# A change to a kernel

A Trainium2 kernel in Tile. Each change is traced through the code before it is run; then its result is given, and at the end why.

## The inputs

From the reference program:

~~~python
D_MODEL = 2048
BATCH = 1
SEQ = 256
DEPTH = 1
GRID_W = 64
CTX_LEN = 256
GLA_HEADS = 4
GLA_DK = 128
GLA_DV = 256
GLA_KEY_WIDTH = GLA_HEADS * GLA_DK
GLA_VAL_WIDTH = GLA_HEADS * GLA_DV
GATE_RANK = 16
GATE_TAU = 16.0
CHUNK = 64
FOURIER_GROUPS = 4
FOURIER_GROUP_DIM = 256
FOURIER_WIDTH = FOURIER_GROUPS * FOURIER_GROUP_DIM
N_BRANCHES = 2
D_FF = 4 * D_MODEL
N_MOD = 6
EPS = 1e-6
POS_TEMP = 10000.0
IN_SPLIT_WIDTHS = (GLA_KEY_WIDTH, GLA_KEY_WIDTH, GLA_VAL_WIDTH, GLA_VAL_WIDTH,
                   GATE_RANK, GATE_RANK, FOURIER_WIDTH, N_BRANCHES * D_MODEL)
IN_WIDTH = (2 * GLA_KEY_WIDTH + 2 * GLA_VAL_WIDTH + 2 * GATE_RANK
            + FOURIER_WIDTH + N_BRANCHES * D_MODEL)
HEAD_DIM = 128
D_MIX = D_MODEL
W_A = 6 * HEAD_DIM
W_B = 6 * HEAD_DIM
N_POOL_GROUPS = 4
POOL_WINDOWS = (2, 4, 8, 16)
G_C = HEAD_DIM
W_C = N_POOL_GROUPS * G_C
D_IN_TOT = 3 * W_A + 2 * W_B + W_C
K_SHORT = 3
K_CONFORMER = 31
K_FFN = 3
D_FF_2 = 5632
RMS_EPS = 1e-6
def setup_inputs(seed=0):
    out = dict(first_inputs(seed))
    for name, value in second_inputs(seed + 1).items():
        if name != "x":
            out[name + "_2"] = value
    return out
def setup_inputs(seed=0):
    import zlib
    import numpy as np
    out = dict(_drawn_inputs(seed))
    spreads = {}
    factors = {'ctx': 3.048,
     'c_ctx': 4.659,
     'norm1_g': 2.803,
     'b_lr_f': 7.175,
     'b_lr_b': 8.0,
     'gla_norm_g': 7.379,
     'conv_b_bias_2': 5.937,
     'ln_b_bias_2': 8.0,
     'conv_ffn_bias_2': 6.973,
     'norm2_g': 4.602}
    for name, (base, spread) in spreads.items():
        noise = np.random.default_rng([zlib.crc32(name.encode()), seed]).standard_normal(out[name].shape)
        drawn = base * np.exp(spread * noise) if base else spread * noise
        out[name] = __import__('jax').numpy.asarray(drawn.astype(out[name].dtype))
    for name, factor in factors.items():
        out[name] = (out[name] * factor).astype(out[name].dtype)
    return out
~~~

## The kernel

This version passes the check below. Parts that the changes do not touch are left out, as marked.

~~~python
from collections import deque
from contextlib import ExitStack
import numpy as np
import concourse.bass as bass
import concourse.tile as tile
from concourse import mybir
F32 = mybir.dt.float32
F32R = mybir.dt.float32r
I32 = mybir.dt.int32
AF = mybir.ActivationFunctionType
ALU = mybir.AluOpType
PSUM = bass.MemoryType.PSUM
P = 128
D = 2048
T = 256
KT = D // P
H = 4
DK = 128
DV = 256
RANK = 16
CH = 64
FG = 4
D_FF = 8192
D_FF2 = 5632
W_A = 768
N_MLP = D_FF // P
# ... lines 27 to 32 stand in the diff
    ("norm1_g", 16), ("norm2_g", 16), ("final_norm_g", 16), ("norm_mix_pre_2", 16),
    ("norm_mix_post_2", 16), ("norm_ffn_pre_2", 16), ("norm_ffn_post_2", 16),
    ("b_mod", 96), ("b_lr_f", 4), ("b_lr_b", 4), ("gla_norm_g", 2),
    ("conv_a_w_2", 18), ("conv_b_w_2", 186), ("conv_b_bias_2", 6), ("ln_b_gain_2", 6),
    ("ln_b_bias_2", 6), ("pool_scale_2", 4), ("conv_ffn_w_2", 264), ("conv_ffn_bias_2", 88),
]:
    VEC[_name] = (_off, _cnt)
    _off += _cnt
NV = _off
class Builder:
    def __init__(self, tc, I, out, dbg=None):
        self.tc, self.nc, self.I, self.out = tc, tc.nc, I, out
        self.todo = deque()
        self.nxt = 32
        self.V, self.A, self.PE = tc.nc.vector, tc.nc.scalar, tc.nc.tensor
    def vec(self, name, i=0, n=1):
        o, c = VEC[name]
        return self.vecs[:, o + i : o + i + n]
    def tt(self, out, a, b, op):
        self.V.tensor_tensor(out=out, in0=a, in1=b, op=op)
    def stt(self, out, a, s, b, op0, op1):
        self.V.scalar_tensor_tensor(out=out, in0=a, scalar=s, in1=b, op0=op0, op1=op1)
    def act(self, out, in_, func, **kw):
# ... lines 56 to 63 stand in the diff
        hi = self.wp.tile([P, 1024], F32R, tag="hi", bufs=4, name="hi")
        lo = self.wp.tile([P, 1024], F32R, tag="lo", bufs=4, name="lo")
        self.act(hi[:, :n], raw[:, :n], AF.Copy)
        self.tt(lo[:, :n], raw[:, :n], hi[:, :n], ALU.subtract)
        return hi, lo
    def block(self, ps, hi, lo, c0, m, pk, start, stop):
        self.mm(ps[:m, :512], hi[:, c0 : c0 + m], pk, start, False)
        self.mm(ps[:m, :256], lo[:, c0 : c0 + m], pk[:, :256], False, stop)
    def linear(self, ps, src, kts, pack, start=True, stop=True, m=P):
        n = len(kts)
        per = 1024 // m
        pieces = -(-n // per)
        done = 0
        for pc in range(pieces):
            cnt = -(-(n - done) // (pieces - pc))
            hi, lo = self.split(src[:, done * m : (done + cnt) * m], cnt * m)
            for b in range(cnt):
                i = done + b
                self.block(ps, hi, lo, b * m, m, pack(kts[i]), start and i == 0, stop and i == n - 1)
            done += cnt
    def linear_k(self, dst, src, nt, kpp, pack):
        npc = src.shape[0]
        for pc in range(npc):
            hi, lo = self.split(src[pc], kpp * nt * P)
            for kk in range(kpp):
                kt = pc * kpp + kk
                for n in range(nt):
                    for banks, pk in zip(dst, pack):
                        self.block(banks[n], hi, lo, (kk * nt + n) * P, P, pk(kt),
                                   kt == 0, kt == npc * kpp - 1)
    def evac(self, out, ps, scale=None, m=P, w=256):
        t = self.tmp.tile([P, w], F32, tag="t", bufs=3, name="ev")
        if scale is None:
            self.act(t[:m], ps[:m, 256:512], AF.Copy)
            self.tt(out, ps[:m, :256], t[:m], ALU.add)
        else:
            if isinstance(scale, float):
                self.act(t[:m], ps[:m, 256:512], AF.Copy, scale=scale)
            else:
                self.act(t[:m], ps[:m, 256:512], AF.Identity, scale=scale)
            self.stt(out, ps[:m, :256], scale, t[:m], ALU.mult, ALU.add)
    def pack(self, pk, src):
        self.act(pk[:, :256], src, AF.Copy)
        self.tt(pk[:, 256:512], src, pk[:, :256], ALU.subtract)
    def pack_scaled(self, pk, src, s):
        self.act(pk[:, :256], src, AF.Identity, scale=s)
        self.stt(pk[:, 256:512], src, s, pk[:, :256].bitcast(F32), ALU.mult, ALU.subtract)
    def colsum(self, ps, col, sqs):
        n = len(sqs)
        for j in range(2):
            for i, s in enumerate(sqs):
                self.mm(ps[:, col + j : col + j + 1], s[:, j * P : (j + 1) * P], self.ones[:, 0:1],
                        i == 0, i == n - 1)
    def rs(self, ps, n, eps, w=2):
        s = self.tmp.tile([P, 8], F32, tag="rs", bufs=4, name="rs")
        self.act(s[:, :w], ps, AF.Sqrt, scale=1.0 / n, bias=self.eps[eps])
        r = self.tmp.tile([P, 8], F32, tag="rr", bufs=4, name="rr")
        self.V.reciprocal(out=r[:, :w], in_=s[:, :w])
        return r
    def bcast(self, out_ps, r, c0=0, n=2):
        for j in range(n):
            dg = self.tmp.tile([P, P], F32, tag="dg", bufs=2, name="dg")
            self.V.tensor_scalar(out=dg, in0=self.ident, scalar1=r[:, c0 + j : c0 + j + 1], scalar2=None,
                                 op0=ALU.mult)
            self.mm(out_ps[:, j * P : (j + 1) * P], self.ones, dg, True, True)
    def bcast_sb(self, r, name, c0=0):
        ps = self.bank("bc", "ms")
        self.bcast(ps, r, c0)
        rb = self.rbp.tile([P, T], F32, tag=name, bufs=1, name=name)
        self.act(rb, ps[:, :T], AF.Copy)
        return rb
    def mod_tile(self, ti):
        acc = self.macc
        for hf in range(2):
            raw = self.wp.tile([P, 1024], F32, tag="raw", bufs=5, name="wm")
            self.nc.sync.dma_start(raw, self.I["w_modt"][ti - 32, :, hf * 1024 : (hf + 1) * 1024])
            self.stt_acc(raw, raw, self.cb[:, hf * 1024 : (hf + 1) * 1024], acc[:, hf, ti - 32 : ti - 31])
    def stt_acc(self, out, a, b, acc):
        self.V.scalar_tensor_tensor(out=out, in0=a, scalar=1.0, in1=b, op0=ALU.mult, op1=ALU.mult,
                                    accum_out=acc)
    def mod_next(self, n, limit):
        for _ in range(n):
            if self.nxt < limit:
                self.mod_tile(self.nxt)
                self.nxt += 1
    def mod_finish(self, which):
        a = (which - 2) * 16
        dst = self.mod[:, which * 16 : which * 16 + 16]
        self.tt(dst, self.macc[:, 0, a : a + 16], self.macc[:, 1, a : a + 16], ALU.add)
        self.tt(dst, dst, self.vec("b_mod", which * 16, 16), ALU.add)
    def build(self):
        with ExitStack() as es:
            tc, nc = self.tc, self.nc
            self.wp = es.enter_context(tc.tile_pool(name="wp", bufs=1))
            self.cp = es.enter_context(tc.tile_pool(name="cp", bufs=1))
# ... lines 159 to 168 stand in the diff
                with pool("sp") as self.gp:
                    self.start(cbp)
                with pool("gl") as self.gp:
                    self.latent()
                with pool("fp") as self.gp:
                    self.fourier()
                with pool("mp") as self.gp:
                    self.merge()
                    self.out_proj()
                with pool("lp") as self.gp:
                    self.mlp()
            with pool("xp") as self.gp:
# ... lines 181 to 194 left out
    def tick(self, n=1):
        for _ in range(n):
            if self.todo:
                self.todo.popleft()()
    def consts(self):
        nc, I, cp = self.nc, self.I, self.cp
        self.vecs = cp.tile([P, NV], F32, name="vecs")
        self.ident = cp.tile([P, P], F32, name="ident")
        self.ones = cp.tile([P, P], F32, name="ones")
        self.cc = cp.tile([P, KT, 2], F32, name="cc")
# ... lines 205 to 210 left out
        nc.scalar.dma_start(self.ident, I["ident"])
        self.V.memset(self.ones, 1.0)
# ... lines 213 to 215 left out
        self.V.memset(e[:, 0:1], 1e-6)
        self.V.memset(e[:, 1:2], 1e-5)
# ... lines 218 to 221 left out
    def load_c(self, pool, src, name):
        t = pool.tile([P, D], F32, name=name)
        self.nc.scalar.dma_start(t, self.I[src].to_broadcast([P, D]))
        self.act(t, t, AF.Silu)
        return t
    def add_pos(self, x, kt, n):
        if kt < 8:
            xr = x.rearrange("p k (r c) -> p k r c", c=64)
            pr = self.posr[:, kt : kt + n, :]
            for k in range(n):
                self.tt(xr[:, k], xr[:, k], pr[:, k, :].unsqueeze(2).to_broadcast([P, 4, 64]), ALU.add)
        else:
            xr = x.rearrange("p k (r c) -> p k r c", c=64)
            for r in range(4):
                self.tt(xr[:, :, r, :], xr[:, :, r, :], self.posc[:, kt - 8 : kt - 8 + n, :], ALU.add)
# ... lines 237 to 243 left out
    def start(self, cbp):
        nc, I, V, gp = self.nc, self.I, self.V, self.gp
        self.act(self.cc, self.cc, AF.Silu)
        cpk = gp.tile([P, KT, 4], F32R, name="cpk")
        self.act(cpk[:, :, 0:2], self.cc, AF.Copy)
        self.tt(cpk[:, :, 2:4], self.cc, cpk[:, :, 0:2], ALU.subtract)
# ... lines 250 to 253 left out
        self.cb = self.load_c(cbp, "c", "cb")
        ccb = self.load_c(gp, "c_ctx", "ccb")
        ps = self.bank("st", "ms")
        for kt in range(KT):
# ... lines 258 to 260 left out
            sq = gp.tile([P, 512], F32, tag="sq5", bufs=2, name="sq")
            self.act(sq, xs[i][:, k, :], AF.Square)
            for j in range(4):
                self.mm(ps[:, j : j + 1], sq[:, j * P : (j + 1) * P], self.ones[:, 0:1],
                        kt == 0 and j == 0, kt == KT - 1 and j == 3)
        r1 = self.rs(ps[:, :4], D, 1e-6, 4)
        pb = self.bank("bc", "ms")
        self.bcast(pb, r1, n=4)
        rb = gp.tile([P, 512], F32, name="rb1")
        self.act(rb, pb, AF.Copy)
        qk = [self.unit([P, 2048], name=f"qkk{i}") for i in range(2)]
        self.qkk = lambda h: qk[h // 2][:, (h % 2) * 768 : (h % 2) * 768 + 768]
        self.lr, self.wlr = qk[0][:64, 1536:2048], qk[1][:64, 1536:2048]
        vt = [self.unit([P, 4, 512], name=f"v{i}") for i in range(2)]
        self.v = lambda tt, c0, c1: vt[c0 // 512][:, tt, c0 % 512 : (c1 - 1) % 512 + 1]
        hs, HL = {}, []
# ... lines 277 to 290 stand in the diff
                    raw = self.wp.tile([P, 1024], F32, tag="raw", bufs=5, name="wmn")
                    nc.sync.dma_start(raw, src)
                for kk in range(per):
                    kt = pc * per + kk
                    c0 = kk * w
                    if split:
                        self.mm(pr[:4, :w], cpk[:, kt, :], hi[:, c0 : c0 + w], kt == 0, False)
# ... lines 298 to 314 stand in the diff
            self.tt(s1[:, ks, :], sacc[:, 0, ks, :], sacc[:, 1, ks, :], ALU.add)
            for j in range(2):
                self.tt(s1[:, ks, j], s1[:, ks, j], self.vec("b_mod", k0, nk), ALU.add)
                self.tt(a1[:, ks, j], pt[:, : 2 * nk].rearrange("p (q j) -> p q j", j=2)[:, :, j],
                        self.vec("b_mod", 16 + k0, nk), ALU.add)
                self.stt(a1[:, ks, j], a1[:, ks, j], 1.0, self.vec("norm1_g", k0, nk), ALU.add, ALU.mult)
            for kt in range(k0, k0 + nk):
                if kt % 2 == 0:
                    ht = self.unit([P, 2, 1024], F32R, f"hs{kt}")
                    hs[kt], hs[kt + 1] = ht[:, 0, :], ht[:, 1, :]
                for j in range(2):
# ... lines 326 to 332 stand in the diff
                HL.append(t)
                for k in range(4):
                    self.act(t[:, k, :].rearrange("p (a t) -> p a t", a=2),
                             hs[i * 4 + k].rearrange("p (a t) -> p a t", a=2)[:, :, 256:512], AF.Copy)
        self.HL = lambda kt: HL[kt // 4][:, kt % 4, :]
        nc.scalar.dma_start(self.wlr[0:16], I["w_lr_f"])
        nc.scalar.dma_start(self.wlr[32:48], I["w_lr_b"])
    def mod_pack(self, hi, lo, src, a, s, rb):
        t = self.tmp.tile([P, T], F32, tag="mp", bufs=2, name="mp")
        self.stt(t, src, a, rb, ALU.mult, ALU.mult)
        self.act(hi, t, AF.Identity, bias=s)
        self.stt(lo, t, s, hi.bitcast(F32), ALU.add, ALU.subtract)
    def accumulate(self, out, ps, first):
        if first:
            self.act(out, ps, AF.Copy)
        else:
            self.tt(out, out, ps, ALU.add)
    def shared(self, gi, k0, nk, hs):
        I = self.I
        npp = 1024 // (nk * P)
        def three(ps, hi, lo, c0, m, i):
            pk = hs[k0 + i]
            wh, wl = hi[:, c0 : c0 + m], lo[:, c0 : c0 + m]
            self.mm(ps[:m], wh, pk[:, :512], i == 0, False)
            self.mm(ps[:m], wh, pk[:, 512:], False, False)
            self.mm(ps[:m], wl, pk[:, :512], False, i == nk - 1)
        for pc in range(4 // npp):
            hi, lo = self.split(I[f"w_k{gi}"][pc], 1024)
            for nn in range(npp):
                ps = self.bank("k")
# ... lines 363 to 373 stand in the diff
                hi, lo = self.split(I[f"w_v{gi}"][nh, pc], 1024)
                for kk in range(2):
                    i = pc * 2 + kk
                    pk = hs[k0 + i]
                    wh, wl = hi[:, kk * 512 : (kk + 1) * 512], lo[:, kk * 512 : (kk + 1) * 512]
                    for tt in range(4):
                        o = (tt % 2) * P + (256 if tt < 2 else 0)
                        xh, xl = pk[:, o : o + P], pk[:, 512 + o : 512 + o + P]
# ... lines 382 to 387 stand in the diff
        I = self.I
        for n in range(4):
            ps = self.bank("q")
            self.linear(ps, I["w_q"][n], range(KT), self.HL)
            self.evac(self.qkk(n)[:, :256], ps, scale=float(DK) ** -0.5)
            self.mod_next(1, 80)
# ... lines 394 to 400 stand in the diff
            if n < 8:
                self.evac(self.g[:, n, :], ps)
            else:
# ... lines 404 to 538 stand in the diff
    def fourier(self):
        nc, I, gp = self.nc, self.I, self.gp
        tab = gp.tile([P, 2, 2, 256], F32, name="tab")
        nc.scalar.dma_start(tab, I["dft"])
        tp = gp.tile([P, 2, 2, 2, 256], F32R, name="tp")
        self.act(tp[:, :, :, 0, :], tab, AF.Copy)
        for hf in range(2):
            self.tt(tp[:, hf, :, 1, :], tab[:, hf], tp[:, hf, :, 0, :], ALU.subtract)
        self.yf = self.packs("yf", 2)
        for g in range(FG):
            Ah = [gp.tile([P, 512], F32R, tag=f"Ah{j}", bufs=1, name="Ah") for j in range(2)]
            Al = [gp.tile([P, 512], F32R, tag=f"Al{j}", bufs=1, name="Al") for j in range(2)]
            for j in range(2):
                ps = self.bank("f1")
                for i in range(2):
                    pk = self.uf(g * 2 + i)
                    uh, ul = pk[:, j * P : (j + 1) * P], pk[:, 256 + j * P : 256 + (j + 1) * P]
                    self.mm(ps, uh, tp[:, i, :, 0, :], i == 0, False)
                    self.mm(ps, uh, tp[:, i, :, 1, :], False, False)
                    self.mm(ps, ul, tp[:, i, :, 0, :], False, i == 1)
                self.act(Ah[j][:, :256], ps[:, :256], AF.Copy)
                self.act(Ah[j][:, 256:], ps[:, 256:], AF.Copy, scale=-1.0)
                self.tt(Al[j][:, :256], ps[:, :256], Ah[j][:, :256], ALU.subtract)
                self.stt(Al[j][:, 256:], ps[:, 256:], -1.0, Ah[j][:, 256:].bitcast(F32), ALU.mult, ALU.subtract)
            for i in range(2):
# ... lines 564 to 570 left out
                y = self.tmp.tile([P, T], F32, tag="ev2", bufs=2, name="y")
                self.evac(y, ps)
                self.pack(self.yf(g * 2 + i), y)
    def block_hl(self, ps, h, l, pk, start, stop):
        self.mm(ps, h, pk, start, False)
        self.mm(ps[:, :256], l, pk[:, :256], False, stop)
    def merge(self):
        I, gp, tmp = self.I, self.gp, self.tmp
        zp = self.packs("z")
        self.z = zp
        for n in range(KT):
            zs = []
            for b in range(2):
                ps = self.bank("gate")
                self.linear(ps, I["w_gate"][b * 16 + n], range(KT), self.HL)
# ... lines 586 to 592 left out
                self.tt(y, y, gt, ALU.mult)
                zs.append(y)
            z = gp.tile([P, T], F32, tag="zz", bufs=2, name="zz")
            self.tt(z, zs[0], zs[1], ALU.add)
# ... lines 597 to 599 left out
    def out_proj(self):
        I, gp, tmp = self.I, self.gp, self.tmp
        self.load_x()
        acc = gp.tile([P, T], F32, name="acc1")
        for n in range(KT):
            ps = self.bank("wo")
            self.linear(ps, I["w_out"][n], range(KT), self.z)
            u = tmp.tile([P, T], F32, tag="ev2", bufs=2, name="u")
            self.evac(u, ps, scale=self.mod[:, 32 + n : 33 + n])
            xs = self.x(n)
            self.tt(xs, xs, u, ALU.add)
            if n == 0:
                self.act(acc, xs, AF.Square)
            else:
                sq = tmp.tile([P, T], F32, tag="sq", bufs=2, name="sq")
                self.act(sq, xs, AF.Square)
                self.tt(acc, acc, sq, ALU.add)
# ... lines 617 to 620 left out
        self.stt(m[:, 64:80], m[:, 64:80], 1.0, self.vec("norm2_g", 0, 16), ALU.add, ALU.mult)
        ps = self.bank("st", "ms")
        self.colsum(ps, 0, [acc])
        rb = self.bcast_sb(self.rs(ps[:, :2], D, 1e-6), "rbl")
        self.h2 = self.packs("h2")
        for kt in range(KT):
            pk = self.h2(kt)
            self.mod_pack(pk[:, :256], pk[:, 256:512], self.x(kt), m[:, 64 + kt : 65 + kt], m[:, 48 + kt : 49 + kt], rb)
    def mlp(self):
        I, gp, tmp = self.I, self.gp, self.tmp
        accs = [gp.tile([P, T], F32, name=f"acc3{i}") for i in range(2)]
        g3, g4 = self.vec("final_norm_g", 0, 16), self.vec("norm_mix_pre_2", 0, 16)
        self.tt(self.g34, g3, g4, ALU.mult)
        hid = self.packs("hid", 8, gp, 2)
        for hf in range(2):
            def relu2(n, ps):
                s = tmp.tile([P, T], F32, tag="ev2", bufs=2, name="s")
                self.evac(s, ps)
                m = tmp.tile([P, T], F32, tag="sq", bufs=2, name="m")
                self.stt(m, s, 0.0, s, ALU.max, ALU.mult)
                self.pack(hid(n), m)
            n0 = 0
            if hf == 0:
                banks = [self.bank("mi") for _ in range(4)]
# ... lines 645 to 648 left out
            for n in range(n0, 32):
                ps = self.bank("mi")
                self.linear(ps, I["w_mi"][hf * 32 + n - 4], range(KT), self.h2)
# ... lines 652 to 654 left out
            if hf == 0:
# ... lines 656 to 659 left out
            for n in range(KT):
                ps = self.bank("mo")
                self.linear(ps, I["w_mo"][n, :, hf * 4096 : (hf + 1) * 4096], range(32), hid)
                u = tmp.tile([P, T], F32, tag="ev2", bufs=2, name="u")
                self.evac(u, ps, scale=self.mod[:, 80 + n : 81 + n])
                xs = self.x(n)
                self.tt(xs, xs, u, ALU.add)
                if hf == 1:
                    self.pack_scaled(self.M(n), xs, self.g34[:, n : n + 1])
                    for i in range(2):
                        kw = dict(scale=self.vec("final_norm_g", n)) if i else {}
                        if n == 0:
                            self.act(accs[i], xs, AF.Square, **kw)
                        else:
                            sq = tmp.tile([P, T], F32, tag="sq", bufs=2, name="sq")
                            self.act(sq, xs, AF.Square, **kw)
                            self.tt(accs[i], accs[i], sq, ALU.add)
        st = self.bank("st", "ms")
        self.colsum(st, 0, [accs[0]])
        self.colsum(st, 2, [accs[1]])
        r3 = self.rs(st[:, :2], D, 1e-6)
        s4 = tmp.tile([P, 2], F32, tag="s4", bufs=1, name="s4")
        self.tt(s4, r3[:, :2], r3[:, :2], ALU.mult)
        self.tt(s4, s4, st[:, 2:4], ALU.mult)
        r4 = self.rs(s4, D, 1e-6)
        r34 = tmp.tile([P, 2], F32, tag="r34", bufs=1, name="r34")
        self.tt(r34, r3[:, :2], r4[:, :2], ALU.mult)
        self.rb34 = self.bcast_sb(r34, "rbl")
        self.rb3 = self.bcast_sb(r3, "rbc")
    def mix_in(self):
        nc, I, V, gp, tmp = self.nc, self.I, self.V, self.gp, self.tmp
        self.Y = self.packs("Y")
        idx = [0]
        def lin(name):
            ps = self.bank(name)
            self.linear(ps, I["w_in2"][idx[0]], range(KT), self.M)
# ... lines 696 to 698 left out
            self.tt(o, o, self.rb34, ALU.mult)
            return o
        def conv31(i, glu, yb):
            self.act(yb, glu, AF.Identity, scale=self.vec("conv_b_w_2", 30 * 6 + i), bias=self.vec("conv_b_bias_2", i))
            for k in range(29, -1, -1):
                s = 30 - k
                self.stt(yb[:, s:], glu[:, : T - s], self.vec("conv_b_w_2", k * 6 + i), yb[:, s:], ALU.mult, ALU.add)
        yb, glus = (self.unit([P, 6, T], name=nm) for nm in ("yb", "glus"))
        for i in range(6):
# ... lines 708 to 710 left out
            self.tt(glus[:, i, :], val, gate, ALU.mult)
# ... lines 712 to 715 left out
        nc.scalar.dma_start(ic, I["invc"].to_broadcast([P, 4 * T]).rearrange("p (g t) -> p g t", g=4))
        for g in range(4):
            u = lin("uc")
            s = u
            for st in range(g + 1):
                w = 1 << st
                s2 = gp.tile([P, T], F32, tag="ws", bufs=2, name="ws")
                self.act(s2[:, :w], s[:, :w], AF.Copy)
                self.tt(s2[:, w:], s[:, w:], s[:, : T - w], ALU.add)
                s = s2
            pd = gp.tile([P, T], F32, tag="pd", bufs=2, name="pd")
            self.tt(pd, s, ic[:, g, :], ALU.mult)
            self.tt(pd, pd, u, ALU.subtract)
            ps = self.bank("pm", "ms")
            self.mm(ps[:, :T], pw[:, g, :], pd, True, True)
            y = gp.tile([P, T], F32, tag="pd", bufs=2, name="py")
            self.act(y, ps[:, :T], AF.Identity, scale=self.vec("pool_scale_2", g))
            self.pack(self.Y(12 + g), y)
        def conv_a(i):
            c = lin("ac")
            v = lin("av")
            self.tt(c, c, v, ALU.mult)
            y = gp.tile([P, T], F32, tag="ya", bufs=2, name="ya")
            self.act(y, c, AF.Identity, scale=self.vec("conv_a_w_2", 2 * 6 + i))
            for s in (1, 2):
                self.stt(y[:, s:], c[:, : T - s], self.vec("conv_a_w_2", (2 - s) * 6 + i), y[:, s:], ALU.mult, ALU.add)
            b = lin("ab")
            self.tt(y, y, b, ALU.mult)
# ... lines 744 to 746 left out
        st = self.bank("st", "ms")
        self.colsum(st, 0, [yb[:, i, :] for i in range(6)])
        mu = tmp.tile([P, 2], F32, tag="s4", bufs=1, name="mu")
        self.act(mu, st[:, :2], AF.Copy, scale=1.0 / 768)
        ps = self.bank("bc", "ms")
        self.bcast(ps, mu)
        for i in range(6):
            self.tt(yb[:, i, :], yb[:, i, :], ps[:, :T], ALU.subtract)
        for i in range(6):
            self.act(glus[:, i, :], yb[:, i, :], AF.Square)
        st = self.bank("st", "ms")
        self.colsum(st, 0, [glus[:, i, :] for i in range(6)])
        rb = self.bcast_sb(self.rs(st[:, :2], 768, 1e-5), "rb5")
        for i in range(6):
            self.tt(yb[:, i, :], yb[:, i, :], rb, ALU.mult)
            self.act(yb[:, i, :], yb[:, i, :], AF.Silu, scale=self.vec("ln_b_gain_2", i), bias=self.vec("ln_b_bias_2", i))
# ... lines 763 to 765 left out
    def mix_out(self):
        I, gp, tmp = self.I, self.gp, self.tmp
        for kt in range(KT):
            self.stt(self.x(kt), self.x(kt), self.vec("final_norm_g", kt), self.rb3, ALU.mult, ALU.mult)
        yv = self.cols16("yv")
        acc = gp.tile([P, T], F32, name="acc5")
        order = list(range(12, 16)) + list(range(6, 12)) + list(range(6))
        for n in range(KT):
            ps = self.bank("w2")
            self.linear(ps, I["w_out2"][n], order, self.Y)
            self.evac(yv(n), ps)
            if n == 0:
                self.act(acc, yv(n), AF.Square)
            else:
                sq = tmp.tile([P, T], F32, tag="sq", bufs=2, name="sq")
                self.act(sq, yv(n), AF.Square)
                self.tt(acc, acc, sq, ALU.add)
        ps = self.bank("st", "ms")
        self.colsum(ps, 0, [acc])
# ... lines 785 to 787 left out
        for kt in range(KT):
            xs = self.x(kt)
            t = tmp.tile([P, T], F32, tag="mp", bufs=2, name="t")
            self.stt(t, yv(kt), self.vec("norm_mix_post_2", kt), rb5, ALU.mult, ALU.mult)
            self.tt(xs, xs, t, ALU.add)
            self.pack_scaled(self.M2(kt), xs, self.vec("norm_ffn_pre_2", kt))
        for kt in range(KT):
            xs = self.x(kt)
            if kt == 0:
                self.act(acc6, xs, AF.Square)
            else:
                sq = tmp.tile([P, T], F32, tag="sq", bufs=2, name="sq")
                self.act(sq, xs, AF.Square)
                self.tt(acc6, acc6, sq, ALU.add)
        ps = self.bank("st", "ms")
        self.colsum(ps, 0, [acc6])
        self.rb6 = self.bcast_sb(self.rs(ps[:, :2], D, 1e-6), "rbl")
    def ffn(self):
        nc, I, gp, tmp = self.nc, self.I, self.gp, self.tmp
# ... lines 807 to 821 left out
        for hf in range(2):
# ... lines 823 to 842 left out
            for n in range(KT):
# ... lines 844 to 847 left out
                else:
# ... lines 849 to 853 left out
                    else:
                        sq = tmp.tile([P, T], F32, tag="sq", bufs=2, name="sq")
                        self.act(sq, F(n), AF.Square)
                        self.tt(acc, acc, sq, ALU.add)
        ps = self.bank("st", "ms")
# ... lines 859 to 876 left out
def host_arrays(inp):
    g = {k: np.asarray(v) for k, v in inp.items()}
    A = {}
# ... lines 880 to 884 left out
    A["sel"] = np.tile(np.eye(2, dtype=np.float32), (2, 1))
    wm = g["w_mod"][0]
    A["w_sht"] = np.ascontiguousarray(wm[:, :D].T).reshape(KT, P, D)
    for gi, (k0, nk) in enumerate(GROUPS):
# ... lines 889 to 894 left out
    lr = np.zeros((D, 64), np.float32)
    lr[:, 0:16] = w[:, 3072:3088]
    lr[:, 32:48] = w[:, 3088:3104]
    for gi, (k0, nk) in enumerate(GROUPS):
# ... lines 899 to 914 left out
    order = [b0 + i + 6 * s for i in range(6) for s in range(2)] + [c0 + i for i in range(4)]
# ... lines 916 to 918 left out
    order = list(range(12, 16)) + list(range(6, 12)) + list(range(6))
# ... lines 920 to 935 left out
    cs = np.stack([np.cos(th), np.sin(th)], axis=1) / 16.0
    A["dft"] = np.ascontiguousarray(cs.reshape(2, P, 2, 256).transpose(1, 0, 2, 3)).astype(np.float32)
    s, t = np.arange(P)[:, None], np.arange(P)[None, :]
    same = (s // CH) == (t // CH)
# ... lines 940 to 943 left out
def kernel(**inputs):
# ... lines 945 to 948 left out
    I = {}
    feed = {}
    for name, a in arrays.items():
        I[name] = nc.dram_tensor(f"in_{name}", a.shape, mybir.dt.from_np(a.dtype), kind="ExternalInput").ap()
# ... lines 953 to 959 left out
~~~

## The check

Each version is built for the chip and then run in the instruction-level simulator with its race detector on. The run must end, and the outputs must be finite and agree with the reference within bounds. A version can fail by a data race, a semaphore race, a deadlock, NaN or inf, wrong values, a read of memory that it has not written, or a refusal by the build. The simulator fills memory that was never written with NaN and refuses most reads of bytes that still belong to an earlier tile. Tile gives a tile its slot at its first write; tiles of one tag take their slots in the order in which the code first writes them, while other ready work may be reordered; a deadlock over slots is found when the kernel is built.

## Change 1, to the kernel above

~~~diff
--- before.py
+++ after.py
@@ -27,6 +27,7 @@
 N_FF = D_FF2 // P
 POOL_WINDOWS = (2, 4, 8, 16)
 GROUPS = ((0, 2), (2, 2), (4, 4), (8, 4), (12, 4))
+SPLIT_GROUPS = (2, 4)
 VEC = {}
 _off = 0
 for _name, _cnt in [
@@ -56,8 +57,8 @@
         self.A.activation(out, in_, func, **kw)
     def mm(self, ps, lhsT, rhs, start, stop):
         self.PE.matmul(ps, lhsT=lhsT, rhs=rhs, start=start, stop=stop)
-    def bank(self, name, tag="mm", dt=F32):
-        return self.psum[tag].tile([P, 512], dt, tag=tag, name=name)
+    def bank(self, name, tag=None):
+        return self.psum.tile([P, 512], F32, tag="ps", name=name)
     def split(self, src, n):
         raw = self.wp.tile([P, 1024], F32, tag="raw", bufs=5, name="raw")
         self.nc.sync.dma_start(raw[:, :n], src)
@@ -159,10 +160,7 @@
             self.up = es.enter_context(tc.tile_pool(name="up", bufs=12))
             self.tmp = es.enter_context(tc.tile_pool(name="tmp", bufs=2))
             self.rbp = es.enter_context(tc.tile_pool(name="rbp", bufs=1))
-            self.psum = {
-                "mm": es.enter_context(tc.tile_pool(name="mm", bufs=5, space=PSUM)),
-                "ms": es.enter_context(tc.tile_pool(name="ms", bufs=3, space=PSUM)),
-            }
+            self.psum = es.enter_context(tc.tile_pool(name="ps", bufs=8, space=PSUM))
             self.consts()
             pool = lambda n: tc.tile_pool(name=n, bufs=1, reuse_waits="tile")
             with pool("cbp") as cbp:
@@ -277,14 +275,14 @@
         a1 = gp.tile([P, KT, 2], F32, name="a1")
         s1 = gp.tile([P, KT, 2], F32, name="s1")
         sacc = gp.tile([P, 2, KT, 2], F32, name="sacc")
-        for gi, (k0, nk) in enumerate(GROUPS):
+        def modulation(gi):
+            k0, nk = GROUPS[gi]
             w = nk * P
-            pr = self.bank("mv", "ms")
+            pr = self.bank("mv")
             per = 1024 // w
-            for pc in range(KT // per):
-                raw = None
+            split = gi in SPLIT_GROUPS
+            def scale(pc):
                 src = I[f"w_sc{gi}"][pc]
-                split = gi in (2, 4)
                 if split:
                     hi, lo = self.split(src, 1024)
                 else:
@@ -298,17 +296,22 @@
                         self.mm(pr[:2, :w], cpk[:, kt, 0:2], lo[:, c0 : c0 + w], False, kt == KT - 1)
                     else:
                         self.mm(pr[:2, :w], self.cc[:, kt, :], raw[:, c0 : c0 + w], kt == 0, kt == KT - 1)
-            for kt in range(k0, k0 + nk):
-                for hf in range(2):
-                    raw = self.wp.tile([P, 1024], F32, tag="raw", bufs=5, name="wms")
-                    nc.sync.dma_start(raw, I["w_sht"][kt, :, hf * 1024 : (hf + 1) * 1024])
-                    for j, cb in enumerate((ccb, self.cb)):
-                        dump = raw if j else gp.tile([P, 1024], F32, tag="dump", bufs=1, name="dump")
-                        self.stt_acc(dump, raw, cb[:, hf * 1024 : (hf + 1) * 1024], sacc[:, hf, kt, j : j + 1])
+            def shift(i):
+                kt, hf = k0 + i // 2, i % 2
+                raw = self.wp.tile([P, 1024], F32, tag="raw", bufs=5, name="wms")
+                nc.sync.dma_start(raw, I["w_sht"][kt, :, hf * 1024 : (hf + 1) * 1024])
+                for j, cb in enumerate((ccb, self.cb)):
+                    dump = raw if j else gp.tile([P, 1024], F32, tag="dump", bufs=1, name="dump")
+                    self.stt_acc(dump, raw, cb[:, hf * 1024 : (hf + 1) * 1024], sacc[:, hf, kt, j : j + 1])
+            for i in range(2 * nk):
+                scale(i)
+                yield
+                shift(i)
+                yield
             m = 4 if split else 2
             row = gp.tile([4, 512], F32, tag="row", bufs=1, name="row")
             self.act(row[:m, :w], pr[:m, :w], AF.Copy)
-            pt = self.bank("mt", "ms")
+            pt = self.bank("mt")
             for q in range(nk):
                 self.mm(pt[:, q * 2 : q * 2 + 2], row[:m, q * P : (q + 1) * P], self.sel[:m, :], True, True)
             ks = slice(k0, k0 + nk)
@@ -326,7 +329,19 @@
                     self.mod_pack(hs[kt][:, j * 256 : j * 256 + 256], hs[kt][:, 512 + j * 256 : 768 + j * 256],
                                   xs[kt // 4][:, kt % 4, j * 256 : j * 256 + 256],
                                   a1[:, kt, j : j + 1], s1[:, kt, j : j + 1], rb[:, j * 256 : j * 256 + 256])
-            self.shared(gi, k0, nk, hs)
+        for _ in modulation(0):
+            pass
+        for gi, (k0, nk) in enumerate(GROUPS):
+            ahead = modulation(gi + 1) if gi + 1 < len(GROUPS) else iter(())
+            n_ahead = 4 * GROUPS[gi + 1][1] if gi + 1 < len(GROUPS) else 0
+            n_here = 4 // (8 // nk) + 1 + nk
+            done = 0
+            for i, _ in enumerate(self.shared(gi, k0, nk, hs)):
+                while done * n_here < (i + 1) * n_ahead:
+                    next(ahead, None)
+                    done += 1
+            for _ in ahead:
+                pass
             if (k0 + nk) % 4 == 0:
                 i = (k0 + nk) // 4 - 1
                 t = self.unit([P, 4, 512], F32R, f"HL{i}")
@@ -363,11 +378,13 @@
                 for i in range(nk):
                     three(ps, hi, lo, (nn * nk + i) * P, P, i)
                 self.accumulate(self.qkk(pc * npp + nn)[:, 256:768], ps, gi == 0)
+            yield
         hi, lo = self.split(I[f"w_lr{gi}"], nk * 64)
         ps = self.bank("lr")
         for i in range(nk):
             three(ps, hi, lo, i * 64, 64, i)
         self.accumulate(self.lr, ps[:64], gi == 0)
+        yield
         for nh in range(2):
             bs = [self.bank("vb") for _ in range(4)]
             for pc in range(nk // 2):
@@ -382,6 +399,7 @@
                         self.mm(bs[tt], xh, wh, i == 0, False)
                         self.mm(bs[tt], xh, wl, False, False)
                         self.mm(bs[tt], xl, wh, False, i == nk - 1)
+                yield
             for tt in range(4):
                 self.accumulate(self.v(tt, nh * 512, nh * 512 + 512), bs[tt], gi == 0)
     def latent(self):
@@ -394,7 +412,7 @@
         gt, ot = self.unit([P, 8, T], name="g"), self.unit([P, 8, T], name="o")
         self.g, self.o = gt, ot
         self.uf = self.packs("uf", 2)
-        gen = self.gla()
+        stages = self.gla()
         for n in range(16):
             ps = self.bank("gu")
             self.linear(ps, I["w_gu"][n], range(KT), self.HL)
@@ -404,135 +422,135 @@
                 u = self.tmp.tile([P, T], F32, tag="ev2", bufs=2, name="u")
                 self.evac(u, ps)
                 self.pack(self.uf(n - 8), u)
-            next(gen, None)
+            next(stages, None)
             if n % 2:
                 self.mod_next(1, 80)
-        for _ in gen:
+        for _ in stages:
             pass
     def gla(self):
         nc, I, V, gp = self.nc, self.I, self.V, self.gp
         wlr, v = self.wlr, self.v
-        nc.scalar.dma_start(wlr[0:16], I["w_lr_f"])
-        nc.scalar.dma_start(wlr[32:48], I["w_lr_b"])
+        TAU = 1.0 / 16.0
+        self.A.preload_act_table_set("natural_log_exp_and_others")
         mk = gp.tile([P, 2, P], I32, name="mk")
         nc.scalar.dma_start(mk, I["mask"])
-        rm = gp.tile([P, 2, T], F32, name="rm")
+        rm = gp.tile([P, T], F32, name="rm")
         V.memset(rm, 1.0)
-        V.memset(rm[:, 0, 0:256:64], 0.0)
-        V.memset(rm[:, 1, 63:256:64], 0.0)
-        one = gp.tile([P, T], F32, name="one")
-        V.memset(one, 1.0)
+        V.memset(rm[:, 0:256:64], 0.0)
+        one = self.ones[:, 0:1].to_broadcast([P, 255])
         msk = [gp.tile([P, T], F32, name=f"ms{d}") for d in range(2)]
         for d in range(2):
             V.memset(msk[d], 0.0)
-        ps_n = None
         sums = gp.tile([P, 8], F32, name="sums")
-        TAU = 1.0 / 16.0
-        for h in range(H):
-            po = self.bank("o", "mm")
-            for d in range(2):
-                z = self.bank("z", "ms")
-                self.mm(z, wlr[d * 32 : d * 32 + 16, h * P : (h + 1) * P], self.lr[d * 32 : d * 32 + 16, :],
-                        True, True)
-                zb = gp.tile([P, 512], F32, tag="zb", name="zb")
-                V.tensor_scalar(out=zb, in0=z, scalar1=self.vec("b_lr_b" if d else "b_lr_f", h), scalar2=None,
-                                op0=ALU.add)
-                e = gp.tile([P, 512], F32, tag="ze", name="ze")
-                self.act(e, zb, AF.Abs)
-                self.act(e, e, AF.Exp, scale=-1.0)
-                self.act(e, e, AF.Ln, bias=self.ones[:, 0:1])
-                la = zb
-                self.stt(la, zb, 0.0, e, ALU.min, ALU.subtract)
-                cs = gp.tile([P, 512], F32, tag="cs", bufs=1, name="cs")
-                if d == 0:
-                    V.tensor_tensor_scan(out=cs[:, :256], data0=rm[:, 0], data1=la[:, 256:512], initial=0.0,
-                                         op0=ALU.mult, op1=ALU.add)
-                    V.tensor_tensor_scan(out=cs[:, 256:511][:, ::-1], data0=one[:, :255], data1=la[:, 1:256][:, ::-1],
-                                         initial=0.0, op0=ALU.mult, op1=ALU.add)
-                    V.memset(cs[:, 511:512], 0.0)
-                    li = 63
-                else:
-                    V.tensor_tensor_scan(out=cs[:, :256][:, ::-1], data0=rm[:, 1][:, ::-1], data1=la[:, 256:512][:, ::-1],
-                                         initial=0.0, op0=ALU.mult, op1=ALU.add)
-                    V.tensor_tensor_scan(out=cs[:, 257:512], data0=one[:, :255], data1=la[:, 0:255],
-                                         initial=0.0, op0=ALU.mult, op1=ALU.add)
-                    V.memset(cs[:, 256:257], 0.0)
-                    li = 0
-                c4 = cs[:, :256].rearrange("p (n c) -> p n c", c=CH)
-                last = c4[:, :, li : li + 1]
-                dd = gp.tile([P, T], F32, tag="dd", bufs=2, name="dd")
-                self.tt(dd.rearrange("p (n c) -> p n c", c=CH), last.to_broadcast([P, 4, CH]), c4, ALU.subtract)
-                ex = gp.tile([P, 1028], F32, tag="ex", bufs=1, name="ex")
-                self.act(ex[:, 0:512], cs, AF.Exp, scale=TAU)
-                self.act(ex[:, 512:768], cs[:, :256], AF.Exp, scale=-TAU)
-                self.act(ex[:, 768:1024], dd, AF.Exp, scale=TAU)
-                self.act(ex[:, 1024:1028].unsqueeze(2), last, AF.Exp, scale=TAU)
-                dec = ex[:, 1024:1028]
-                qk = gp.tile([P, 512], F32, tag="qk", bufs=1, name="qk")
-                self.tt(qk, self.qkk(h)[:, :512], ex[:, 0:512], ALU.mult)
-                kk = gp.tile([P, 512], F32, tag="kk", bufs=2, name="kk")
-                self.tt(kk.rearrange("p (a t) -> p a t", a=2), self.qkk(h)[:, 512:768].unsqueeze(1).to_broadcast([P, 2, T]),
-                        ex[:, 512:1024].rearrange("p (a t) -> p a t", a=2), ALU.mult)
-                qd = qk[:, :256]
-                tr = self.bank("tr", "ms")
-                for j in range(2):
-                    self.PE.transpose(tr[:, j * P : (j + 1) * P], kk[:, 256 + j * P : 256 + (j + 1) * P], self.ident)
-                for j in range(2):
-                    self.PE.transpose(tr[:, 256 + j * P : 256 + (j + 1) * P], qk[:, 256 + j * P : 256 + (j + 1) * P],
-                                      self.ident)
-                kT = gp.tile([P, 512], F32, tag="kT", bufs=1, name="kT")
-                self.act(kT, tr, AF.Copy)
-                yield
-                s0 = self.bank("s0", "ms")
-                for j in range(2):
-                    self.mm(s0[:, :256], kT[:, 256 + j * P : 256 + (j + 1) * P], v(2 + j, h * DV, (h + 1) * DV),
-                            j == 0, j == 1)
-                S = gp.tile([P, DV], F32, tag="S", bufs=2, name="S")
-                self.act(S, s0[:, :256], AF.Copy)
-                sc = self.bank("sc", "ms")
-                for j in range(2):
-                    self.mm(sc[:, j * P : (j + 1) * P], kk[:, j * P : (j + 1) * P], qk[:, j * P : (j + 1) * P], True, True)
-                for j in range(2):
-                    V.copy_predicated(msk[d][:, j * P : (j + 1) * P], mk[:, d, :], sc[:, j * P : (j + 1) * P])
-                for j in range(2):
-                    for vh in range(2):
-                        self.mm(po[:, vh * 256 + j * P : vh * 256 + (j + 1) * P],
-                                v(j, h * DV + vh * P, h * DV + (vh + 1) * P),
-                                msk[d][:, j * P : (j + 1) * P], d == 0 and j == 0 and vh == 0, False)
-                order = range(4) if d == 0 else range(3, -1, -1)
-                for i, n in enumerate(order):
-                    for vh in range(2):
-                        self.mm(po[:, vh * 256 + n * CH : vh * 256 + (n + 1) * CH], S[:, vh * P : (vh + 1) * P],
-                                qk[:, n * CH : (n + 1) * CH], False, d == 1 and i == 3 and vh == 1)
-                    if i < 3:
-                        U = self.bank("U", "ms")
-                        r0 = (n % 2) * CH
-                        self.mm(U[:, :256], kT[r0 : r0 + CH, (n // 2) * P : (n // 2 + 1) * P],
-                                v(n // 2, h * DV, (h + 1) * DV)[r0 : r0 + CH], True, True)
-                        S2 = gp.tile([P, DV], F32, tag="S", bufs=2, name="S")
-                        self.stt(S2, S, dec[:, n : n + 1], U[:, :256], ALU.mult, ALU.add)
-                        S = S2
-                if d == 0:
-                    yield
-            oh = self.o[:, 2 * h : 2 * h + 2, :].rearrange("p a t -> p (a t)")
-            self.act(oh, po, AF.Copy)
-            sqs = [self.tmp.tile([P, T], F32, tag="sq", bufs=2, name="osq") for _ in range(2)]
-            for vh in range(2):
-                self.act(sqs[vh], po[:, vh * 256 : vh * 256 + 256], AF.Square)
-            st = self.bank("st", "ms")
-            self.colsum(st, 0, sqs)
-            V.tensor_copy(sums[:, 2 * h : 2 * h + 2], st[:, :2])
+        st = {}
+        def prep(u):
+            h, d = u // 2, u % 2
+            z = self.bank("z")
+            self.mm(z, wlr[d * 32 : d * 32 + 16, h * P : (h + 1) * P], self.lr[d * 32 : d * 32 + 16, :], True, True)
+            la = gp.tile([P, 512], F32, tag="zb", name="zb")
+            V.tensor_scalar(out=la, in0=z, scalar1=self.vec("b_lr_b" if d else "b_lr_f", h), scalar2=None,
+                            op0=ALU.add)
+            e = gp.tile([P, 512], F32, tag="ze", name="ze")
+            self.act(e, la, AF.Abs)
+            self.act(e, e, AF.Exp, scale=-1.0)
+            self.act(e, e, AF.Ln, bias=self.ones[:, 0:1])
+            self.stt(la, la, 0.0, e, ALU.min, ALU.subtract)
+            cs = gp.tile([P, 512], F32, tag="cs", bufs=1, name="cs")
+            scan = lambda out, d0, d1: V.tensor_tensor_scan(out=out, data0=d0, data1=d1, initial=0.0,
+                                                            op0=ALU.mult, op1=ALU.add)
+            if d == 0:
+                scan(cs[:, :256], rm, la[:, 256:512])
+                scan(cs[:, 256:511][:, ::-1], one, la[:, 1:256][:, ::-1])
+                V.memset(cs[:, 511:512], 0.0)
+            else:
+                scan(cs[:, :256][:, ::-1], rm, la[:, 256:512][:, ::-1])
+                scan(cs[:, 257:512], one, la[:, 0:255])
+                V.memset(cs[:, 256:257], 0.0)
+            li = 0 if d else CH - 1
+            c4 = cs[:, :256].rearrange("p (n c) -> p n c", c=CH)
+            last = c4[:, :, li : li + 1]
+            ex = gp.tile([P, 512], F32, tag="ex", bufs=1, name="ex")
+            self.tt(ex[:, 256:].rearrange("p (n c) -> p n c", c=CH), last.to_broadcast([P, 4, CH]), c4, ALU.subtract)
+            dec = gp.tile([P, 4], F32, tag="dec", bufs=4, name="dec")
+            self.act(dec.unsqueeze(2), last, AF.Exp, scale=TAU)
+            self.act(ex[:, :256], cs[:, :256], AF.Exp, scale=-TAU)
+            self.act(ex[:, 256:], ex[:, 256:], AF.Exp, scale=TAU)
+            self.act(cs, cs, AF.Exp, scale=TAU)
+            qk = gp.tile([P, 512], F32, tag="qk", bufs=3, name="qk")
+            self.tt(qk, self.qkk(h)[:, :512], cs, ALU.mult)
+            kk = gp.tile([P, 512], F32, tag="kk", bufs=2, name="kk")
+            self.tt(kk.rearrange("p (a t) -> p a t", a=2), self.qkk(h)[:, 512:768].unsqueeze(1).to_broadcast([P, 2, T]),
+                    ex.rearrange("p (a t) -> p a t", a=2), ALU.mult)
+            st[u] = dict(h=h, d=d, qk=qk, kk=kk, dec=dec)
+        def turn(u):
+            s = st[u]
+            tr = self.bank("tr")
+            for i in range(4):
+                src = s["kk"][:, 256 + i * P : 384 + i * P] if i < 2 else s["qk"][:, i * P : i * P + P]
+                self.PE.transpose(tr[:, i * P : (i + 1) * P], src, self.ident)
+            kT = s["kT"] = gp.tile([P, 512], F32, tag="kT", bufs=2, name="kT")
+            self.act(kT, tr, AF.Copy)
+        def states(u):
+            s = st[u]
+            h, d, kT, kk, qk, dec = (s[k] for k in ("h", "d", "kT", "kk", "qk", "dec"))
+            order = list(range(4)) if d == 0 else list(range(3, -1, -1))
+            pa, pb = self.bank("U0"), self.bank("U1")
+            pu = [pa[:, :DV], pb[:, :DV], pa[:, DV:]]
+            for i, n in enumerate(order[:3]):
+                r0 = (n % 2) * CH
+                self.mm(pu[i], kT[r0 : r0 + CH, (n // 2) * P : (n // 2 + 1) * P],
+                        v(n // 2, h * DV, (h + 1) * DV)[r0 : r0 + CH], True, True)
+            for j in range(2):
+                self.mm(pb[:, DV:], kT[:, 256 + j * P : 256 + (j + 1) * P], v(2 + j, h * DV, (h + 1) * DV),
+                        j == 0, j == 1)
+            sc = self.bank("sc")
+            for j in range(2):
+                self.mm(sc[:, j * P : (j + 1) * P], kk[:, j * P : (j + 1) * P], qk[:, j * P : (j + 1) * P], True, True)
+            S = s["S"] = gp.tile([P, 4, DV], F32, tag="S", bufs=1, name="S")
+            self.act(S[:, 0, :], pb[:, DV:], AF.Copy)
+            for i in range(3):
+                self.stt(S[:, i + 1, :], S[:, i, :], dec[:, order[i] : order[i] + 1], pu[i], ALU.mult, ALU.add)
+            for j in range(2):
+                V.copy_predicated(msk[d][:, j * P : (j + 1) * P], mk[:, d, :], sc[:, j * P : (j + 1) * P])
+        def outputs(u):
+            s = st.pop(u)
+            h, d, qk, S = (s[k] for k in ("h", "d", "qk", "S"))
+            order = list(range(4)) if d == 0 else list(range(3, -1, -1))
+            if d == 0:
+                self.po = self.bank("o")
+            po = self.po
+            for j in range(2):
+                for vh in range(2):
+                    self.mm(po[:, vh * 256 + j * P : vh * 256 + (j + 1) * P],
+                            v(j, h * DV + vh * P, h * DV + (vh + 1) * P),
+                            msk[d][:, j * P : (j + 1) * P], d == 0 and j == 0 and vh == 0, False)
+            for i, n in enumerate(order):
+                for vh in range(2):
+                    self.mm(po[:, vh * 256 + n * CH : vh * 256 + (n + 1) * CH], S[:, i, vh * P : (vh + 1) * P],
+                            qk[:, n * CH : (n + 1) * CH], False, d == 1 and i == 3 and vh == 1)
+            if d == 1:
+                self.act(self.o[:, 2 * h : 2 * h + 2, :].rearrange("p a t -> p (a t)"), po, AF.Copy)
+                sqs = [self.tmp.tile([P, T], F32, tag="sq", bufs=2, name="osq") for _ in range(2)]
+                for vh in range(2):
+                    self.act(sqs[vh], po[:, vh * 256 : vh * 256 + 256], AF.Square)
+                pn = self.bank("st")
+                self.colsum(pn, 0, sqs)
+                V.tensor_copy(sums[:, 2 * h : 2 * h + 2], pn[:, :2])
+        for r in range(2 * H + 3):
+            for k, f in ((3, outputs), (2, states), (1, turn), (0, prep)):
+                if 0 <= r - k < 2 * H:
+                    f(r - k)
             yield
         r = self.rs(sums, DV, 1e-6, 8)
         self.yg = self.packs("yg", 2)
         gf = self.g.rearrange("p a t -> p (a t)")
         self.act(gf, gf, AF.Silu)
         for h in range(H):
-            ps = self.bank("bc", "ms")
+            ps = self.bank("bc")
             self.bcast(ps, r, 2 * h)
             for vh in range(2):
                 i = 2 * h + vh
-                t = gp.tile([P, T], F32, tag="dd", bufs=2, name="on")
+                t = self.tmp.tile([P, T], F32, tag="mp", bufs=2, name="on")
                 self.stt(t, self.o[:, i, :], self.vec("gla_norm_g", vh), ps[:, :T], ALU.mult, ALU.mult)
                 self.tt(t, t, self.g[:, i, :], ALU.mult)
                 self.pack(self.yg(i), t)
~~~

### Trace

1. Hunks in order.
- `SPLIT_GROUPS` is a new constant.
- `bank` draws every PSUM tile from one tag `"ps"`; the argument `tag` is ignored.
- Pools `mm` (5) and `ms` (3) become one pool of 8 banks.
- The `GROUPS` loop body becomes the generator `modulation`, with `scale` and `shift` alternating; touches `pr`, tags `raw`, `hi`, `lo`, `dump`, and `sacc`.
- A driver interleaves `modulation(gi + 1)` with `shared(gi)`; the `HL` copy stays at the end of the loop body, under its `(k0 + nk) % 4 == 0`.
- `shared` gains three `yield` points.
- `latent` renames `gen` to `stages`.
- `gla` drops two `wlr` loads, adds `preload_act_table_set`, uses one `rm` and a broadcast `one`, and splits into `prep`, `turn`, `states`, `outputs`. New or changed tags: `ex`, `dec` (4), `qk` (3), `kk` (2), `kT` (2), `S` (1, now [P,4,DV]); banks `U0`, `U1`.
- The final norm takes `t` from `tmp` tag `mp`.

2. `modulation` counts. The old loop ran `KT // per` pieces. For nk=2: w=256, per=4, 4 pieces, and `2 * nk` = 4. For nk=4: w=512, per=2, 8 = `2 * nk`. `shift(i)` gives kt = k0 + i//2, hf = i%2, covering every `sacc[:, hf, kt, j]` before `s1` reads it. The counts agree.

3. Driver. Yields of `shared`: for nk=2, npp=4, so 1 + 1 + 2·1 = 4, and `n_here` = 4//4 + 1 + 2 = 4. For nk=4: 2 + 1 + 4 = 7 = `n_here`. `for _ in ahead: pass` finishes the tail, so `hs` of group gi+1 is written before `shared(gi + 1)`. The `enumerate` loop exhausts `shared`, so its last `accumulate` is emitted.

4. Does the single PSUM tag run out in `start`? Live together: four `vb`, one `pr`; `pt` comes after `shared` ends, since at most `n_ahead` = all yields are consumed inside the loop. That is at most 6 of 8. `hi`/`lo` tiles from `scale` are read by matmuls emitted straight after, and `pr` depends on nothing later than its own DMAs. No cycle forms.

5. `up` pool (12 units). With the lookahead, `ht` tiles of the next group exist before the `HL` copy. At gi=2: `xs` (4 at most), `qk` 2, `vt` 2, `HL0`, `hs4`, `hs6`; the tail of `modulation(3)` adds `hs8`. Its last reads free `xs[0]` and `xs[1]` earlier, leaving xs2, xs3, 4 of qk/vt, HL0, hs4, hs6, hs8, hs10 = 11, then HL1 = 12. At gi=3: xs3, 4, HL0, HL1, hs8, hs10, hs12, hs14 = 11, HL2 = 12. This fits exactly if `unit` uses one slot per call; `unit` and the `xs` allocation are left out.

6. Removed `wlr` loads. `start` keeps `nc.scalar.dma_start(self.wlr[0:16], ...)` and `[32:48]`, the rows that `prep` reads. Those bytes are written.

7. `prep`. For d=1, `scan(cs[:, :256][:, ::-1], rm, ...)` takes `rm` forward with zeros at 0, 64, 128, 192. The old reversed `rm[:, 1]` had zeros at 255−63=192, 128, 64, 0 in scan order: identical. `cs` columns 256..510 plus 511 (d=0), or 257..511 plus 256 (d=1), are all written. `dec` and `ex` read `cs` before `self.act(cs, cs, AF.Exp)` overwrites it in code order. `ex[:, :256]` = exp(−τ·cs) and `ex[:, 256:]` = exp(τ·(last−cs)) equal the old `ex[512:1024]`. `one` is a step-0 free dimension on VectorE starting at partition 0; the scan's acceptance of it is not stated, and the Trainium skill does not say.

8. `turn`. i=0,1: `kk[:, 256:384]`, `kk[:, 384:512]`. i=2,3: `qk[:, 256:384]`, `qk[:, 384:512]`. Same layout of `kT` as before.

9. SBUF slots in the pipeline, round r emitting outputs(r−3), states(r−2), turn(r−1), prep(r). `qk(u)` is last read in round u+3, and `qk(u+3)` is written later in that round: 3 suffice. `kk(u)` is last read by states in round u+2, before prep(u+2): 2 suffice. `S(u)` is read by outputs in round u+3 before states(u+1) writes: 1 suffices. `msk[d]` is written in round u+2, read in u+3, rewritten in u+4. The stage order closes each one. The 11 rounds are run by the 16 calls of `next(stages, None)` in `latent`.

10. PSUM in `gla`. `po` lives across two rounds; a round adds `U0`, `U1`, `sc`, `tr`, `z`, `st`, and `gu`, each released by reads emitted right after. No bank waits on a later one.

11. `states`, row tiles. `r0 = (n % 2) * CH` sets the start partition, and so the row tile. For d=0, order[:3] = 0,1,2: `pu[0]` = `pa[:, :DV]` at r0=0, `pu[1]` = `pb[:, :DV]` at r0=64, `pu[2]` = `pa[:, DV:]` at r0=0. For d=1, 3,2,1: `pa` gets r0=64 twice, `pb[:, :DV]` gets r0=0. Both writes to `pa` come from the same row tile, so `pa` is safe.

12. Is `pb` safe? For d=0 it takes the 64-row matmul on rows 64..127, then two K=128 matmuls into `pb[:, DV:]` on rows 0..127. The Trainium skill page "PSUM — Partial Sum Buffer" says the measured collision is between different row tiles of one tiling mode. The full-array matmul occupies rows 64..127 too, so it overlaps the tile instead of running beside it, and matmuls complete in program order per that page. It is not the measured case. A detector that compares only row positions could still flag tile (64,0) against (0,0) on bank `pb`; no semaphore separates them. This remains a possible, not certain, conflict.

13. Written-bits in `pa`, `pb`. The same page says a first matmul clears bits over the bank, not data. `pu[0]` is complete (`True, True`) before `pu[2]` clears; `pu[1]` is complete before the `j == 0` start in `pb[:, DV:]`, and j=1 then accumulates on set bits. All values survive.

14. Cross-engine reads of `pb`: ScalarE reads `pb[:, DV:]`, VectorE reads `pb[:, :DV]`; both are in one tile, which Tile serializes, and the `S` chain orders them as well. `S[:, i+1] = S[:, i]·dec[order[i]] + pu[i]` matches the old recurrence, with one PSUM input.

15. `outputs`. `po` starts once at d=0, j=0, vh=0, which clears the bank; the other three blocks overwrite on clear bits, and later matmuls add. Other banks' starts do not touch it. `self.po` is set for d=0 and reused next round for d=1. `S[:, i]` pairs with chunk `order[i]`, as before.

16. Space in `gl`, KiB per partition. Old: rm 2, one 1, dd 2, ex 4, qk 2, kT 2, S 2 = 15. New: rm 1, ex 2, qk 6, kT 4, S 4, dec about 0.1 = 17.1. Growth is about 2 KiB; the total cannot be formed from the printed lines. `preload_act_table_set` names a set holding both exp and ln; its builder is not printed.

17. Weighing. The arithmetic and indices match the passing version. No fault is certain. Possible ones, by order met: a build refusal for space, the broadcast scan operand or the preload; a slot deadlock in `up`, which fits at exactly 12; a bank conflict on `pb`. The riskiest new access is the K=128 write into `pb[:, DV:]` after the 64-row write; `pu = [pa[:, :DV], pb[:, :DV], pa[:, DV:]]` keeps the two distinct 64-row tiles in separate banks. The forecast is a pass.

Verdict before the run: it passes the check (chance of passing: 62 in 100).

### Result

The version passed the check.

## Why change 1 passed

A near version failed with a data race:

~~~text
PsumBankConflict: PSUM bank conflict (core 0): PE WRITE(U0_2257) and the earlier PE WRITE(U0_2257) both use PSUM bank 6, partitions 0-31, and nothing orders them: the earlier instruction is PE instruction #1051 and engine PE is only synchronized with PE instructions through #1017. PSUM collision: two Tensor Engine matmuls from different row tiles (stationary operands at SBUF partitions 0 and 64, tiling mode 64x128) write the same PSUM bank quadrant (partitions 0-127 and 0-127) without ordering. The PE array runs different row tiles of one tiling mode concurrently; on trn2 this is NRT error 1004 (PSUM_COLLISION) at 4 or more fp32 columns per matmul and silently wrong sums at 1-2 columns.
[cut]
~~~

From that version to this one:

~~~diff
--- before.py
+++ after.py
@@ -495,11 +495,12 @@
             h, d, kT, kk, qk, dec = (s[k] for k in ("h", "d", "kT", "kk", "qk", "dec"))
             order = list(range(4)) if d == 0 else list(range(3, -1, -1))
-            pu = [self.bank("U0"), self.bank("U1")]
+            pa, pb = self.bank("U0"), self.bank("U1")
+            pu = [pa[:, :DV], pb[:, :DV], pa[:, DV:]]
             for i, n in enumerate(order[:3]):
                 r0 = (n % 2) * CH
-                self.mm(pu[i // 2][:, (i % 2) * DV : (i % 2 + 1) * DV], kT[r0 : r0 + CH, (n // 2) * P : (n // 2 + 1) * P],
+                self.mm(pu[i], kT[r0 : r0 + CH, (n // 2) * P : (n // 2 + 1) * P],
                         v(n // 2, h * DV, (h + 1) * DV)[r0 : r0 + CH], True, True)
             for j in range(2):
-                self.mm(pu[1][:, DV:], kT[:, 256 + j * P : 256 + (j + 1) * P], v(2 + j, h * DV, (h + 1) * DV),
+                self.mm(pb[:, DV:], kT[:, 256 + j * P : 256 + (j + 1) * P], v(2 + j, h * DV, (h + 1) * DV),
                         j == 0, j == 1)
             sc = self.bank("sc")
@@ -507,8 +508,7 @@
                 self.mm(sc[:, j * P : (j + 1) * P], kk[:, j * P : (j + 1) * P], qk[:, j * P : (j + 1) * P], True, True)
             S = s["S"] = gp.tile([P, 4, DV], F32, tag="S", bufs=1, name="S")
-            self.act(S[:, 0, :], pu[1][:, DV:], AF.Copy)
+            self.act(S[:, 0, :], pb[:, DV:], AF.Copy)
             for i in range(3):
-                self.stt(S[:, i + 1, :], S[:, i, :], dec[:, order[i] : order[i] + 1],
-                         pu[i // 2][:, (i % 2) * DV : (i % 2 + 1) * DV], ALU.mult, ALU.add)
+                self.stt(S[:, i + 1, :], S[:, i, :], dec[:, order[i] : order[i] + 1], pu[i], ALU.mult, ALU.add)
             for j in range(2):
                 V.copy_predicated(msk[d][:, j * P : (j + 1) * P], mk[:, d, :], sc[:, j * P : (j + 1) * P])
~~~

The place most likely to break is `states`, where three 64-row matmuls with `r0 = (n % 2) * CH` write into two PSUM banks. The Trainium skill page "PSUM — Partial Sum Buffer" gives the rule: two TensorE writes from different row tiles of one tiling mode must not go unsynchronized into one bank quadrant. The message states the same rule.

The near version wrote `pu[i // 2][:, (i % 2) * DV : ...]`, so i=0 and i=1 shared `U0`. For d=0 these are n=0 (r0=0) and n=1 (r0=64). That matches the message: two writes to `U0_2257`, stationary operands at partitions 0 and 64, tiling mode 64x128.

The line `pu = [pa[:, :DV], pb[:, :DV], pa[:, DV:]]` pairs i=0 with i=2 in `pa`. These are n=0,2 (r0=0 twice) for d=0 and n=3,1 (r0=64 twice) for d=1. The other row tile goes to `pb`, whose remaining writers are the K=128 matmuls into `pb[:, DV:]`, a different tiling mode, which the rule does not name.

The earlier kernel was protected by `U = self.bank("U", "ms")` inside the loop, one tile per matmul. The mixed-mode pair in `pb` was not run on a chip.

The trace in hindsight. Step 11 decided it: "Both writes to `pa` come from the same row tile". Step 12 correctly left `pb` outside the one-tiling-mode case; the pass shows the simulator does not flag it.

Step 4's "at most 6 of 8" is a loose bound: four `vb` plus `pr` are 5, and `pt` follows `shared`; its conclusion holds. Step 1 lists `kk` among the new or changed tags, but its shape and `bufs=2` are the same before and after.

Step 5 rested on the left-out `unit` and `xs` lines, and its "exactly 12" is an overcount by the printed ones: `mod_pack` in `modulation(3)` and `modulation(4)` makes the last printed reads of `xs[2]` and `xs[3]` before `HL1` and `HL2` are written, so each count is 11. Steps 7 and 16 left the broadcast `one`, `preload_act_table_set` and total space open. The pass settles these for the build and simulator: no refusal, no slot deadlock. It settles nothing about `pb` on the chip.

To carry over. When a change packs several matmuls with fewer than 128 contraction rows into shared PSUM banks, list each matmul's start partition for every loop order, and check that no bank quadrant receives unsynchronized writes from two row tiles of one tiling mode.
